# A change to a kernel

A Trainium2 kernel in raw Bass. Each change is traced through the code before it is run; then its result is given, and at the end why.

## The inputs

From the reference program:

~~~python
D_MODEL = 1024
BATCH = 1
SEQ = 512
DEPTH = 1
NSA_HEADS = 8
NSA_KV_GROUPS = 2
NSA_HPG = NSA_HEADS // NSA_KV_GROUPS
NSA_HEAD_DIM = 64
CMP_BLOCK = 32
CMP_STRIDE = 16
CMP_HIDDEN = 256
SLC_BLOCK = 64
SLC_COUNT = 16
WINDOW = 512
Q_BLOCK = 128
ROPE_THETA = 500000.0
ROPE_DIM = NSA_HEAD_DIM // 4
RET_HEADS = 4
RET_HEAD_DIM = 128
RET_CHUNK = 128
RET_ROT_BASE = 10000.0
MLP_HIDDEN = 4 * D_MODEL
NORM_EPS = 1e-6
NEG = -1e30
BIG = 1e30
NSA_Q_W = NSA_HEADS * NSA_HEAD_DIM
NSA_KV_W = NSA_KV_GROUPS * NSA_HEAD_DIM
RET_W = RET_HEADS * RET_HEAD_DIM
IN_SIZES = (NSA_Q_W, NSA_KV_W, NSA_KV_W, NSA_KV_W, NSA_KV_W, NSA_KV_W, NSA_KV_W, 3 * NSA_HEADS,
            RET_W, RET_W, RET_W, RET_W, D_MODEL, D_MODEL)
IN_WIDTH = sum(IN_SIZES)
CHUNK = 64
HEAD_DIM = 64
FOX_HEADS = 8
DSA_HEADS = 8
IDX_HEADS = 8
IDX_DIM = 32
TOPK_MAX = 256
ROPE_FRACTION = 4
D_FF = 2816
N_SUBLAYERS = 3
FOX_WIDTH = FOX_HEADS * HEAD_DIM
DSA_WIDTH = DSA_HEADS * HEAD_DIM
D_IN = sum(IN_SIZES_2)
def setup_inputs(seed=0):
    out = dict(first_inputs(seed))
    for name, value in second_inputs(seed + 1).items():
        if name != "x":
            out[name + "_2"] = value
    return out
def setup_inputs(seed=0):
    import zlib
    import numpy as np
    out = dict(_drawn_inputs(seed))
    spreads = {}
    factors = {'norm_mix': 3.777,
     'cmp_pos_k': 8.0,
     'cmp_pos_v': 3.876,
     'norm_mlp': 3.072,
     'norm_final': 2.802,
     'ada_b_2': 3.493,
     'norm_g_2': 4.241,
     'fox_f_bias_2': 64.0,
     'fox_qk_g_2': 8.0,
     'dsa_qk_g_2': 8.0}
    for name, (base, spread) in spreads.items():
        noise = np.random.default_rng([zlib.crc32(name.encode()), seed]).standard_normal(out[name].shape)
        drawn = base * np.exp(spread * noise) if base else spread * noise
        out[name] = jnp.asarray(drawn.astype(out[name].dtype))
    for name, factor in factors.items():
        out[name] = (out[name] * factor).astype(out[name].dtype)
    return out
~~~

## The kernel

This version passes the check below. Parts that the changes do not touch are left out, as marked.

~~~python
import math
from contextlib import ExitStack
import numpy as np
import concourse.bass as bass
from concourse import mybir
F32 = mybir.dt.float32
F32R = mybir.dt.float32r
I32 = mybir.dt.int32
ALU = mybir.AluOpType
ACT = mybir.ActivationFunctionType
AX = mybir.AxisListType.X
P = 128
S = 512
NT = S // P
D = 1024
KD = D // P
# ... lines 17 to 22 left out
MAGIC = 12582912.0
# ... lines 24 to 31 left out
C_ID, C_MEAN, C_HD128, C_HD64, C_PN, C_PR, C_PI, C_CAUSAL, C_ADM, C_CMP, C_MISC = [i * P for i in range(11)]
C_AV = C_MISC
C_INV = C_MISC + NT
C_EPS = C_INV + 4
C_EPS2 = C_EPS + 1
C_END = C_EPS2 + 1
# ... lines 38 to 50 left out
def proj_blocks():
    rope = lambda t, i, trig, perm, scale=1.0: ("rope", t, i, trig, perm, scale)
    nsa = [("B", W1["q"] + 128 * b, 256, True, [rope("qT", 2 * b + c, 0, C_PN, 0.125) for c in range(2)]) for b in range(2)]
# ... lines 54 to 56 left out
    rq = [("B", W1["rq"] + 256 * b, 128, False, [rope("rqT", 2 * b + c, 1, C_PR) for c in range(2)]) for b in range(2)]
    rk = [("B", W1["rk"] + 256 * b, 128, False,
# ... lines 59 to 89 left out
def mix_kernel(nc, T, out):
    with ExitStack() as ctx:
        def sem(name):
            return ctx.enter_context(nc.semaphore(name))
        base = 16512
        used = [base]
        def sb(name, shape, dt=F32, at=None):
            size = int(np.prod(shape[1:])) * 4
            if at is None:
                at = used[0]
                used[0] += (size + 31) // 32 * 32
                assert used[0] <= 229344, used[0]
            return nc.alloc_sbuf_tensor_at(name, list(shape), dt, offset=at)
        KB = 1024
# ... lines 104 to 109 left out
        R = used[0]
# ... lines 111 to 143 left out
        rowS = sb("rowS", [P, NT, 48], F32, R + 43 * KB)
        FThl = sb("FThl", [P, S], F32R, R + 44 * KB)
# ... lines 146 to 150 left out
        mixhi2 = sb("mixhi2", [P, KD, S], F32R, R)
        O2 = {"a": (t4("foxhi", 0, 4, F32R), t4("foxlo", 8, 4, F32R)),
              "b": (t4("dsahi", 16, 4, F32R), t4("dsalo", 24, 4, F32R))}
        trig = sb("trig", [P, 2, 2, S])
        cst = sb("cst", [P, C_END])
# ... lines 156 to 158 left out
        geff = sb("geff", [P, 24])
        foxb = sb("foxb", [8, 1])
        st = sb("st", [P, 4, S])
        tmp = sb("tmp", [P, 4, S])
        rstd = sb("rstd", [P, S])
        gtil, gsq, gfin = sb("gtil", [P, 8]), sb("gsq", [P, 8]), sb("gfin", [P, 8])
        early, root = sb("early", [P, 8]), sb("root", [P, 6, NT])
        hidrow = rstd[:, :].rearrange("p (v n) -> p v n", v=2)
# ... lines 167 to 172 stand in the diff
        twice = sb("twice", [8, P])
        cmask = sb("cmask", [P, S])
        nmax, ssum, rcpg = sb("nmax", [P, 4, 4]), sb("ssum", [P, 4, 4]), sb("rcpg", [P, 4, 4])
        posf = tmp[:, 3, :]
        SQUARES = [st[:, k, :] for k in range(4)] + [tmp[:, k, :] for k in range(4)]
        late_a, late_b, late_c = t4("late_a", 24), t4("late_b", 48), t4("late_c", 56)
        LATE = ([late_b[:, k, :] for k in range(4)] + [late_c[:, k, :] for k in range(4)],
                [late_a[:, k, :] for k in range(4)] + [late_c[:, k, :] for k in range(4)])
        blkf = tmp[:, 2:4, :].rearrange("p a n -> p (a n)")[:, 0:CMP_S * 62].rearrange("p (s c) -> p s c", s=CMP_S)
        gsig2 = sb("gsig2", [P, 2, S], F32, used[0])
# ... lines 183 to 186 left out
        P3 = [st, tmp, trig[:, :, :, :].rearrange("p a b n -> p (a b) n")]
# ... lines 188 to 192 left out
        ps = ctx.enter_context(nc.psum_tensor("ps", [P, 8, S], F32))
        col = lambda c, n=1: cst[:, c:c + n]
        ident = cst[:, C_ID:C_ID + P]
        def ada_slot(u):
            return trig[:, u % ADA_SLOTS, :, :].rearrange("p a n -> p (a n)")
        def modsum(b):
            return (Pb, PT)[b % 2][:, :, :].rearrange("p a n -> p (a n)")
        w_landed = [sem(f"w_landed{i}") for i in range(SLOTS)]
        w_hi = sem("w_hi")
        w_split = sem("w_split")
        w_used = sem("w_used")
        ld_x = [sem(f"ld_x{t}") for t in range(NT)]
        ld_rest, ld_misc = sem("ld_rest"), sem("ld_misc")
        x_summed = sem("x_summed")
        ld_cst, ld_rows, ld_pos, ld_dmat, ld_w2 =  (sem(n) for n in ("ld_cst", "ld_rows", "ld_pos",
                                                                          "ld_dmat", "ld_w2"))
        ld_wsm = sem("ld_wsm")
        wsm_hi, wsm_ready = sem("wsm_hi"), sem("wsm_ready")
        x_turned, x_ready = sem("x_turned"), sem("x_ready")
        vec_turned, vec_ready, vec_scaled = sem("vec_turned"), sem("vec_ready"), sem("vec_scaled")
        cond_sig, cond_ready = sem("cond_sig"), sem("cond_ready")
# ... lines 214 to 219 stand in the diff
        n_sq, n_sum, n_root, n_t, n_hi, h_ready = (sem(n) for n in ("n_sq", "n_sum", "n_root", "n_t", "n_hi", "h_ready"))
        dve = sem("dve_chain")
        act = sem("act_chain")
        pj_mm, pj_ev, pj_post, pj_root, pj_dve, pj_silu = (sem(n) for n in ("pj_mm", "pj_ev", "pj_post", "pj_root",
                                                                             "pj_dve", "pj_silu"))
        rt_qk, rt_sd, rt_pv, rt_ev, rt_sum, rt_root, rt_rcp, rt_m, rt_o, rt_hi, rt_done = (
            sem(n) for n in ("rt_qk", "rt_sd", "rt_pv", "rt_ev", "rt_sum", "rt_root", "rt_rcp", "rt_m", "rt_o", "rt_hi", "rt_done"))
        cm_shift, cm_blk, cm_sig, cm_hid, cm_turn, cm_hidT, cm_out, cm_done = (
            sem(n) for n in ("cm_shift", "cm_blk", "cm_sig", "cm_hid", "cm_turn", "cm_hidT", "cm_out", "cm_done"))
        f_z, f_e, f_l, f_scan, f_copied, f_hi, f_ready = (sem(n) for n in ("f_z", "f_e", "f_l", "f_scan",
                                                                            "f_copied", "f_hi", "f_ready"))
        ix_mm, ix_relu, ix_acc = sem("ix_mm"), sem("ix_relu"), sem("ix_acc")
        mx_ready, ix_sel = sem("mx_ready"), sem("ix_sel")
        dn_done = sem("dn_done")
        up_mm, up_relu, up_t, up_hi, up_ready = (sem(n) for n in ("up_mm", "up_relu", "up_t", "up_hi", "up_ready"))
        ff_g, ff_u, ff_sig, ff_m1, ff_m2, ff_hi, ff_ready = (sem(n) for n in ("ff_g", "ff_u", "ff_sig", "ff_m1", "ff_m2",
                                                                              "ff_hi", "ff_ready"))
        y_turned, y_ready, y_stored = sem("y_turned"), sem("y_ready"), sem("y_stored")
        BL = dict(zip(("nsa", "rq", "rk", "rvg", "fox", "dsa"), proj_blocks()))
        PLAN = {name: plan_projection(b) for name, b in BL.items()}
        G0, P0, R0, SL0 = {}, {}, {}, {}
        g = p = r = sl = 0
        n_out = {"A": 4, "G": 2, "B": 2, "K": 6}
        for name, blocks in BL.items():
            G0[name], P0[name], R0[name], SL0[name] = g, p, r, sl
            g += sum(n_out[b[0]] for b in blocks)
            p += sum(len(t) for t in PLAN[name][1])
            r += sum(k == "ms" for t in PLAN[name][1] for k, _ in t)
            sl += sum(c[0] == "silu" for b in blocks if b[0] == "B" for c in b[4])
        PEND = dict(zip(BL, [*list(P0.values())[1:], p]))
        GEND = dict(zip(BL, [*list(G0.values())[1:], g]))
        post_event, last_event = {}, {}
        for name in BL:
            p = P0[name]
            for turn in PLAN[name][1]:
                for kind, v in turn:
                    post_event[name, kind, v] = p
# ... lines 257 to 260 left out
        for name in BL:
            for v in range(len(PLAN[name][0])):
                SLOT_FREE[name, v] = slot_event.get(v % 4, -1) + 1
                slot_event[v % 4] = last_event[name, v]
        MS_EVENT = {}
        n_ms = {}
        for name in BL:
            for turn in PLAN[name][1]:
                for kind, v in turn:
                    if kind == "ms":
# ... lines 271 to 276 stand in the diff
        for name, blocks in BL.items():
            g, s = G0[name], AT[name]
            for b in blocks:
                s += {"A": 2, "B": 2, "K": 1, "G": 0}[b[0]]
                for x in range(n_out[b[0]]):
                    if b[0] != "G" and x == {"A": 3, "B": 1, "K": 3}[b[0]]:
                        OUT_DONE[g] = (w_used, s)
                    else:
# ... lines 285 to 297 left out
        for d, name in enumerate(X_BEFORE_DOWN):
# ... lines 299 to 312 left out
        SELECTED = [0, 0, 4, 12, 20, 27, 34, 40, 46, 57, 68, 78, 88, 96, 102, 102, 102, 102, 102]
        at_qk, at_max, at_exp, at_nrm, at_tr, at_pt, at_pv, at_hi, at_done = (
            {ph: sem(f"{ph}_{w}") for ph in ("nsa", "fd")} for w in ("qk", "max", "exp", "nrm", "tr", "pt", "pv", "hi", "done"))
        mb_g, mb_p, mb_sig, mb_m = (sem(n) for n in ("mb_g", "mb_p", "mb_sig", "mb_m"))
        ma_g, ma_p, ma_sig, ma_m, ma_t, ma_hi = (sem(n) for n in ("ma_g", "ma_p", "ma_sig", "ma_m", "ma_t", "ma_hi"))
        masks_ready = sem("masks_ready")
# ... lines 319 to 341 left out
        def _(sp):
# ... lines 343 to 379 left out
            def load_rows(name, w, k0):
                s0 = AT[name]
                K = DOWN_K[name]
# ... lines 383 to 464 left out
        def _(pool):
# ... lines 466 to 474 left out
            def lows(start, end):
# ... lines 476 to 497 left out
        def _(pe):
# ... lines 499 to 506 left out
            def turn_vectors():
# ... lines 508 to 510 left out
                pe.transpose(ps[:, 3, 0:V2_N], rows[0:V2_N, P:2 * P], cst[0:V2_N, C_ID:C_ID + V2_N]).then_inc(vec_turned, 1)
# ... lines 512 to 529 left out
            def idle(n, count):
# ... lines 531 to 533 left out
                hi, _ = slab(s, 8)
                for _ in range(count):
                    pe.matmul(ps[:, 1, :], hi[:, 0, :], whi[:, s % SLOTS, 0:S], start=True, stop=True)
            def token_sums(src, bank, first, last):
                for t in range(NT):
                    mm = pe.matmul(ps[:, bank, t:t + 1], src[:, t * P:t * P + P], cst[:, C_MEAN:C_MEAN + 1],
# ... lines 540 to 550 left out
                pe.wait_ge(lt_rcp, e + 1)
                spread(1 + e, 7).then_inc(lt_all, 1)
            def projection(name, hn):
                chunks, turns = PLAN[name]
                s, g = AT[name], G0[name]
                p, v = P0[name], 0
                out_of = []
                blocks = BL[name]
# ... lines 559 to 564 stand in the diff
                for n in range(len(blocks) + 2):
                    if n < len(blocks):
                        b = blocks[n]
                        if b[0] == "B":
                            banks = [bank(g + c) for c in range(2)]
                            for q in range(2):
                                pe.wait_ge(w_split, s + 1)
                                hi, lo = slab(s)
                                for x in range(8):
# ... lines 574 to 578 left out
                                    mm = three(ps[:, banks[c], :], hi[:, k, cc], lo[:, k, cc], hhi[:, kk, :], hlo[:, kk, :],
# ... lines 580 to 584 left out
                            for c in range(2):
                                if b[4][c][0] in ("rope", "norm", "normrope"):
                                    out_of.append(g + c)
                            g += 2
                        elif b[0] == "A":
                            banks = [bank(g + t) for t in range(NT)]
                            for q in range(2):
                                pe.wait_ge(w_split, s + 1)
                                hi, lo = slab(s)
# ... lines 594 to 618 left out
                        else:
                            pe.wait_ge(w_split, s + 1)
                            hi, lo = slab(s, KD)
# ... lines 622 to 640 left out
                    for kind, v in turns[n]:
                        c = chunks[v]
                        if p >= 4:
                            pe.wait_ge(pj_dve, p - 3)
                        if kind == "ms":
                            pe.wait_ge(pj_ev, out_of[v] + 1)
                            m = post_ms(name, v)
                            pe.matmul(ps[:, 4 + p % 4, :], cst[:, C_HD64:C_HD64 + P], SQ[m % 4], start=True, stop=True)\
                              .then_inc(pj_post, 1)
                        else:
                            if c[0] == "rope":
                                pe.wait_ge(pj_ev, out_of[v] + 1)
# ... lines 653 to 658 stand in the diff
            def head_sum(h):
                pe.wait_ge(rt_ev, h + 1)
                pe.matmul(ps[:, 3 + h % 2, :], cst[:, C_HD128:C_HD128 + P], SQ[h], start=True, stop=True).then_inc(rt_sum, 1)
            def retention():
                def pv(x):
                    h, j = x // NT, x % NT
                    pe.wait_ge(rt_sd, x + 1)
                    if j == 0 and h >= 2:
                        pe.wait_ge(rt_root, h - 1)
                    pe.matmul(ps[:, 3 + h % 2, j * P:S], rv[:, j, h * P:h * P + P], tmp[:, x % 4, 0:S - j * P],
                              start=j == 0, stop=j == NT - 1).then_inc(rt_pv, 1)
                pe.wait_ge(pj_dve, PEND["rvg"])
                pe.wait_ge(pj_ev, GEND["rvg"])
                for x in range(16 + 2):
                    if x < 16:
# ... lines 674 to 676 left out
                        pe.matmul(ps[:, x % 3, 0:S - j * P], rkT[:, h, j * P:j * P + P], rqT[:, h, j * P:S],
# ... lines 678 to 682 left out
            def compress_hidden(kv):
                name = ("cmpk", "cmpv")[kv]
                pe.wait_ge(cm_blk, kv + 1)
                pe.wait_ge(pj_ev, GEND[("rq", "rk")[kv]])
                for q in range(4):
                    s = AT[name] + q
                    pe.wait_ge(w_split, s + 1)
                    hi, lo = slab(s)
# ... lines 691 to 695 left out
            def compress_out():
                pe.wait_ge(cm_hid, 2)
                pe.wait_ge(ld_w2, 32)
                pe.wait_ge(pj_dve, PEND["rvg"])
# ... lines 700 to 734 left out
            def branch(name, d, k0, k1, outs, outs_ready):
# ... lines 736 to 750 left out
                hi, lo = slab(s)
# ... lines 752 to 761 left out
            def nsa_attention():
                def score_pair(u, p):
                    i, cc, b = UNITS1[u]
                    n, x = WIDTH1[u], 4 * u + 2 * p
                    if x >= 2:
                        pe.wait_ge(at_exp["nsa"], x - 1)
                    for g in range(2):
                        rows_ = slice(64 * g, 64 * g + 64)
                        k = kcmpT[rows_, 0:32] if b == 0 else kvT[rows_, 1 + b, 0:n]
                        pe.matmul(ps[:, (x + g) % 3, 0:k.shape[-1]], qT[rows_, 2 * cc + p, i * P:(i + 1) * P], k,
                                  start=True, stop=True).then_inc(at_qk["nsa"], 1)
                def turn(u, j):
# ... lines 774 to 801 left out
                for r in range(n + 2):
# ... lines 803 to 805 left out
                    half = (nb + 1) // 2
# ... lines 807 to 817 left out
            def mix_last(name, outs, outs_ready):
                s = AT[name]
                b4, b8 = (4, 8) if name[-1] == "2" else (0, 0)
                for n in range(4):
                    for c in range(2):
                        pe.wait_ge(*((ma_sig, b8 + 2 * (n - 1) + c + 1) if n else (mb_m, b8 + 6 + c + 1)))
                    for q in range(2):
                        pe.wait_ge(w_split, s + 1)
                        hi, lo = slab(s)
# ... lines 827 to 836 left out
                    hi, lo = slab(s)
# ... lines 838 to 855 left out
            def fd_attention():
# ... lines 857 to 876 left out
                def turn(u, j):
# ... lines 878 to 928 left out
            def down(name, ahi, alo, ready, ready0, banks_free):
                K, s0 = DOWN_K[name], AT[name]
                def one(k, i=None, j=0):
# ... lines 932 to 941 left out
                    hi, lo = slab(s, KD)
# ... lines 943 to 964 left out
                for m in range(KD):
                    for k in last:
                        hi, lo = slab(s0 + k, KD)
# ... lines 968 to 972 left out
            def up(h):
                s0, u0 = AT[f"up{h}"], 16 * h
                def blocks(i, first=False, before=()):
                    for b in range(2):
                        for q in range(2):
# ... lines 978 to 981 left out
                            hi, lo = slab(s0 + j)
# ... lines 983 to 999 left out
                turn = lambda b: lambda: turn_modulation(b)
# ... lines 1001 to 1004 left out
            def ffn_up(f, h, hn):
# ... lines 1006 to 1008 left out
                def blocks(i, first=False, before=()):
                    for w, done, free in ((0, ff_g, ff_m1), (1, ff_u, ff_m2)):
                        for q in range(2):
# ... lines 1012 to 1015 left out
                            hi, lo = slab(s0 + j)
# ... lines 1017 to 1033 left out
                if f == 0 and h == 0:
                    turn = lambda b: lambda: turn_modulation(b)
# ... lines 1036 to 1110 left out
        def _(sc):
            def high(s, i=None, per=SLOTS):
# ... lines 1113 to 1122 left out
                if i is None and s < 4:
                    sc.activation(by_head(whi, slot, 0), by_group(raw, slot, 0), ACT.Copy)
                    sc.activation(by_head(whi, slot, 1), by_group(raw, slot, 1), ACT.Copy).then_inc(w_hi, 1)
                else:
                    sc.activation(whi[:, slot, :], raw[:, slot, :], ACT.Copy).then_inc(w_hi, 1)
# ... lines 1128 to 1135 left out
            def norm(n, late=()):
                if n == 0:
# ... lines 1138 to 1146 left out
                    sc.activation(root[:, 0, :], early[:, 1:1 + NT], ACT.Sqrt, bias=col(C_EPS), scale=1.0 / D).then_inc(n_root, 1)
                    for m in (7, 6, 5, 4):
                        sc.wait_ge(x_turned, KD - m)
                        sc.activation(xT[:, m, :], ps[:, m, :], ACT.Copy).then_inc(x_ready, 1)
                    sc.wait_ge(vec_turned, 1)
                    sc.activation(vec[:, :], ps[:, 2, 0:P], ACT.Copy).then_inc(vec_ready, 1)
                    sc.wait_ge(vec_turned, 2)
                    sc.activation(vec2[:, :], ps[:, 3, 0:V2_N], ACT.Copy).then_inc(vec_ready, 1)
# ... lines 1155 to 1172 left out
                for m in range(KD):
# ... lines 1174 to 1179 left out
                    else:
                        sc.activation(hhi[:, m, :], st[:, 2 + m % 2, :], ACT.Copy).then_inc(n_hi, 1)
            def plain_highs(n, late):
                for m in range(KD):
                    sc.wait_ge(x_ready, X_BEFORE_NORM[n] + m + 1)
                    sc.activation(hhi[:, m, :], xT[:, m, :], ACT.Identity, scale=GAIN[n][:, m:m + 1]).then_inc(n_hi, 1)
# ... lines 1186 to 1190 left out
            def projection(name, hooks={}):
# ... lines 1192 to 1195 left out
                for n in range(len(BL[name]) + 2):
                    if n in hooks:
                        hooks[n]()
                    if n < len(BL[name]):
                        b = BL[name][n]
                        if b[0] == "K":
# ... lines 1202 to 1204 left out
                            for t in range(NT):
                                sc.wait_ge(*OUT_DONE[g])
                                sc.activation(dvrow[:, t, :], ps[:, g % 4, 64:128], ACT.Copy)
                                sc.activation(dkrow[:, t, :].rearrange("p (a d) -> p a d", a=2),
                                              ps[:, g % 4, 0:64].unsqueeze(1).broadcast_to([P, 2, 64]), ACT.Copy)\
                                  .then_inc(pj_ev, 1)
                                g += 1
                        for c in (b[4] if b[0] in "BK" else ()):
                            sc.wait_ge(*OUT_DONE[g])
                            o = ps[:, g % 4, :]
                            if c[0] == "copy":
                                sc.activation(BUF[c[1]][:, c[2], :], o, ACT.Copy).then_inc(pj_ev, 1)
                            elif c[0] == "silu":
                                if silu - 2 >= SL0[name]:
                                    sc.wait_ge(pj_silu, silu - 1)
                                sc.activation(Pb[:, silu % 2, :], o, ACT.Copy)
                                sc.activation(PT[:, silu % 2, :], o, ACT.Sigmoid).then_inc(pj_ev, 1)
                                silu += 1
                            else:
                                if SLOT_FREE[name, v]:
                                    sc.wait_ge(pj_dve, SLOT_FREE[name, v])
                                scale = c[5] if c[0] == "rope" else 1.0
                                a = sc.activation(st[:, v % 4, :], o, ACT.Copy, scale=scale)
                                if c[0] != "rope":
                                    if msq >= 4:
# ... lines 1230 to 1235 stand in the diff
                        if b[0] == "A":
                            for t in range(NT):
                                sc.wait_ge(*OUT_DONE[g])
                                sc.activation(BUF[b[3][0]][:, t, b[3][1]:b[3][1] + 256], ps[:, g % 4, 0:256], ACT.Copy)\
                                  .then_inc(pj_ev, 1)
                                g += 1
                        if b[0] == "G":
                            w = b[1]
                            sc.wait_ge(*OUT_DONE[g])
                            sc.activation(narrowT[0:w, :], ps[0:w, g % 4, :], ACT.Copy).then_inc(pj_ev, 1)
# ... lines 1246 to 1249 left out
                            else:
                                sc.activation(rowS[:, :, :], rows_of, ACT.Copy).then_inc(pj_ev, 1)
                            g += 2
                    for kind, _ in turns[n]:
                        if kind == "ms":
                            sc.wait_ge(pj_post, p + 1)
                            sc.activation(SQ[root % 4], ps[:, 4 + p % 4, :], ACT.Sqrt, bias=col(C_EPS)).then_inc(pj_root, 1)
                            root += 1
                        p += 1
                    if n < len(BL[name]):
# ... lines 1260 to 1262 left out
            def retention_high(h):
                sc.wait_ge(rt_o, h + 1)
                sc.activation(O1["b"][0][:, h, :], rkT[:, h, :], ACT.Copy).then_inc(rt_hi, 1)
            def retention():
                for h in range(4):
# ... lines 1268 to 1271 left out
                    sc.activation(SQ[h], ps[:, 3 + h % 2, :], ACT.Sqrt, bias=col(C_EPS)).then_inc(rt_root, 1)
            def shift_dmas(kv):
                for g in range(2):
                    src = kvT[64 * g:64 * g + 64, kv, :]
                    sc.dma_start(kshift[0:64, g, :], src).then_inc(cm_shift, 16)
                    sc.dma_start(kshift[64:128, g, 0:S - 1], src[:, 1:S]).then_inc(cm_shift, 16)
            def nsa_attention():
                def exponentials(u, p):
                    for g in range(2):
                        h = 2 * p + g
                        x = 4 * u + h
                        sc.wait_ge(at_max["nsa"], x + 1)
                        if u >= 3 and h == 0:
                            sc.wait_ge(at_tr["nsa"], TURNS1[u - 2])
                        sc.activation(P3[u % 3][:, h, 0:WIDTH1[u]], ps[:, x % 3, 0:WIDTH1[u]], ACT.Exp, scale=-1.0,
                                      bias=nmax[:, u % 4, h:h + 1], accum_out=ssum[:, u % 4, h:h + 1]).then_inc(at_exp["nsa"], 1)
                def copy_turned(u, j):
                    t, nk = TURNS1[u] + j, min(P, WIDTH1[u])
                    sc.wait_ge(at_tr["nsa"], t + 1)
                    if t >= 4:
                        sc.wait_ge(at_pv["nsa"], t - 3)
                    else:
                        sc.wait_ge(rt_m, t + 1)
                    sc.activation(SQ[t % 4][0:nk, :], ps[0:nk, 3 + t % 2, :], ACT.Copy).then_inc(at_pt["nsa"], 1)
                def outputs(i):
                    sc.wait_ge(at_pv["nsa"], TURNS1[6 * i + 6])
                    sc.activation(O1["a"][0][:, :, i * P:(i + 1) * P], ps[:, 5, :].rearrange("p (c n) -> p c n", c=4),
                                  ACT.Copy).then_inc(at_hi["nsa"], 1)
                n = len(UNITS1)
                for r in range(n + 2):
# ... lines 1302 to 1304 left out
                    half = (nb + 1) // 2
# ... lines 1306 to 1312 left out
                    if r < n:
# ... lines 1314 to 1316 left out
                        if step == 1:
# ... lines 1318 to 1320 left out
                            sc.activation(branch_gate("mixb1", m, c), ps[:, 6 + c, :], ACT.Tanh, scale=0.5).then_inc(mb_sig, 1)
                outputs(3)
            def mix_last(name, hi):
                b8 = 8 if name[-1] == "2" else 0
                for n in range(4):
# ... lines 1326 to 1332 left out
                    for c in range(2):
                        sc.wait_ge(ma_t, b8 + 2 * n + c + 1)
                        sc.activation(hi[:, 2 * n + c, :], tmp[:, c, :], ACT.Copy).then_inc(ma_hi, 1)
# ... lines 1336 to 1401 left out
            def forget_keys():
                sc.wait_ge(f_copied, 1)
                sc.activation(FThl[:, :], ps[:, 5, :], ACT.Copy).then_inc(f_hi, 1)
            def up(h):
                u0 = 16 * h
                counts, unit = ((MOD_UP0, ADA_SLOTS), (MOD_UP1, 24 + ADA_SLOTS))[h]
                for n in range(16):
# ... lines 1409 to 1418 left out
                    if h == 0 and n == 14:
                        sc.wait_ge(lt_all, 1)
                        sc.activation(rstd[:, :], ps[:, 7, :], ACT.Copy).then_inc(root_ready, 1)
                    sc.wait_ge(up_t, u0 + n + 1)
                    sc.activation(hidhi[:, n, :], tmp[:, n % 4, :], ACT.Copy).then_inc(up_hi, 1)
# ... lines 1424 to 1432 left out
            def ffn_up(f, h):
                u0 = 22 * f + 12 * h
                def chunks(i, units=(0, 0)):
# ... lines 1436 to 1446 left out
                    for c in range(2):
# ... lines 1448 to 1450 left out
                        sc.activation(o, tmp[:, 2 + c, :], ACT.Copy).then_inc(ff_hi, 1)
# ... lines 1452 to 1454 left out
                if f == 0 and h == 0:
                    for i in range(6):
# ... lines 1457 to 1460 left out
                        elif i == 3:
                            sc.wait_ge(lt_sum, 2)
                            sc.activation(root[:, 2, :], ps[:, 6, 0:NT], ACT.Sqrt, bias=col(C_EPS)).then_inc(lt_root, 1)
                        elif i == 5:
                            sc.wait_ge(lt_all, 2)
                            sc.activation(rstd[:, :], ps[:, 7, :], ACT.Copy).then_inc(root_ready, 1)
# ... lines 1467 to 1474 left out
            sc.dma_start(cst[:, 0:C_HD128], T["consts"][:, 0:C_HD128]).then_inc(ld_cst, 16)
            for t in range(NT):
                sc.dma_start(xrow[:, t, :], T["x"][0, t * P:(t + 1) * P, :]).then_inc(ld_x[t], 16)
            with nc.allow_non_contiguous_dma(reason="9 narrow columns"):
                sc.dma_start(cst[:, C_MISC:C_END], T["consts"][:, C_MISC:C_END]).then_inc(ld_misc, 16)
# ... lines 1480 to 1486 left out
            for at, v in ((V2_FQ, T["fox_qk_g_2"][0]), (V2_DQ, T["dsa_qk_g_2"][0])):
                for half in range(2):
                    sc.dma_start(rows[at:at + 2, P + 64 * half:P + 64 * half + 64], v).then_inc(ld_rows, 16)
            sc.dma_start(foxb[:, :], T["fox_f_bias_2"][0].rearrange("(h a) -> h a", a=1)).then_inc(ld_rows, 16)
            sc.dma_start(posi[:, :], T["positions"].broadcast_to([P, S])).then_inc(ld_pos, 16)
            sc.dma_start(cst[:, C_HD128:C_MISC], T["consts"][:, C_HD128:C_MISC]).then_inc(ld_rest, 16)
# ... lines 1493 to 1508 left out
            def sines(table):
                for f in range(2):
                    sc.wait_ge(trig_arg, 4 * table[1] + 2 * table[0] + f + 1)
                    sc.activation(trig[:, table[0], f, :], trig[:, table[0], f, :], ACT.Sin).then_inc(trig_ready, 1)
            def compress_sigmoids(kv):
                name = ("cmpk", "cmpv")[kv]
                for q in range(4):
# ... lines 1516 to 1526 stand in the diff
            projection("rk")
            compress_sigmoids(1)
            sc.dma_start(dmat[:, :, :], T["decay"].rearrange("p (h n) -> p h n", h=4)).then_inc(ld_dmat, 16)
            projection("rvg")
            retention()
            nsa_attention()
            sc.wait_ge(wsm_ready, 1)
            win2 = T["w_in_2"][0].rearrange("(k p) n -> p k n", p=P)
            sc.wait_ge(pj_ev, GEND["nsa"])
# ... lines 1536 to 1548 left out
            sc.dma_start(posi[:, :], T["positions_2"].broadcast_to([P, S])).then_inc(ld_pos, 16)
# ... lines 1550 to 1567 left out
            for t in range(NT):
                for b in range(2):
                    sc.wait_ge(y_turned, 2 * t + b + 1)
                    sc.activation(xrow[:, t, 512 * b:512 * b + 512], ps[:, 2 * t + b, :], ACT.Copy).then_inc(y_ready, 1)
        @block.vector
        def _(v_):
            ve = v_
            chain = [0]
            def link(ins):
                chain[0] += 1
                ins.then_inc(dve, 1)
                ve.wait_ge(dve, chain[0])
# ... lines 1580 to 1611 left out
            def add_squares(n, m):
# ... lines 1613 to 1616 left out
                ve.tensor_tensor(SQUARES[m], SQUARES[m - 1], SQUARES[m], ALU.add).then_inc(n_add, 1)
            def plain_low(n, m):
                ve.wait_ge(n_hi, 8 * H_NORM[n] + m + 1)
                ve.scalar_tensor_tensor(out=hlo[:, m, :], in0=xT[:, m, :], scalar=GAIN[n][:, m:m + 1],
                                        in1=hhi[:, m, :].bitcast(F32), op0=ALU.mult, op1=ALU.subtract).then_inc(h_ready, 1)
            def late_add(e, m):
# ... lines 1623 to 1625 left out
                ve.tensor_tensor(LATE[e][m], LATE[e][m - 1], LATE[e][m], ALU.add).then_inc(lt_add, 1)
            def late_root(e):
                if e == 0:
                    ve.wait_ge(lt_sum, 1)
                    link(ve.tensor_scalar(root[:, 1, :], ps[:, 6, 0:NT], col(C_EPS), None, ALU.add))
                else:
                    ve.wait_ge(lt_root, 1)
                ve.reciprocal(root[:, 1 + e, :], root[:, 1 + e, :]).then_inc(lt_rcp, 1)
            def final_norm():
                ve.wait_ge(root_ready, 2)
# ... lines 1636 to 1665 stand in the diff
                        hooks[n]()
                    if n < len(BL[name]):
                        b = BL[name][n]
                        if b[0] == "B":
                            for c in range(2):
                                if b[4][c][0] == "silu":
                                    ve.wait_ge(pj_ev, g + c + 1)
                                    ve.tensor_tensor(srg[:, b[4][c][2], :], Pb[:, silu % 2, :], PT[:, silu % 2, :],
# ... lines 1674 to 1679 stand in the diff
                            r = SQ[root % 4]
                            ve.wait_ge(pj_root, root + 1)
                            link(ve.reciprocal(r, r))
                            dst = BUF[c[1]][:, c[2], :] if c[0] == "norm" else st[:, v % 4, :]
                            gc = QKG[c[3]]
                            ve.scalar_tensor_tensor(out=dst, in0=st[:, v % 4, :], scalar=vec2[:, gc:gc + 1], in1=r,
                                                    op0=ALU.mult, op1=ALU.mult).then_inc(pj_dve, 1)
# ... lines 1687 to 1693 stand in the diff
                            if p >= 1:
                                ve.wait_ge(pj_dve, p)
                            link(ve.tensor_tensor(tmp[:, 0, :], st[:, v % 4, :], trig[:, tb, 0, :], ALU.mult))
                            link(ve.tensor_tensor(tmp[:, 1, :], ps[:, 4 + p % 4, :], trig[:, tb, 1, :], ALU.mult))
                            ve.tensor_tensor(BUF[c[1]][:, c[2], :], tmp[:, 0, :], tmp[:, 1, :], ALU.add)\
                              .then_inc(pj_dve, 1)
                        p += 1
            def retention():
# ... lines 1702 to 1704 left out
                for h in range(4):
                    for j in range(NT):
                        n = S - j * P
# ... lines 1708 to 1716 left out
            def compress_blocks(kv):
# ... lines 1718 to 1729 left out
                ve.tensor_tensor(blklo[:, :, :], blkf, blkhi[:, :, :].bitcast(F32), ALU.subtract).then_inc(cm_blk, 1)
# ... lines 1731 to 1741 left out
            def nsa_attention():
                def maxima(u, p):
                    for g in range(2):
                        h = 2 * p + g
                        ve.wait_ge(at_qk["nsa"], 4 * u + h + 1)
                        if u >= 4 and h == 0:
                            ve.wait_ge(at_exp["nsa"], 4 * (u - 3))
# ... lines 1749 to 1751 left out
                        ve.tensor_tensor_reduce(scores, scores, mask, -1.0, -2.0 * NEG, ALU.add, ALU.min,
                                                nmax[:, u % 4, h:h + 1]).then_inc(at_max["nsa"], 1)
                def normalise(u):
# ... lines 1755 to 1757 left out
                    ve.wait_ge(at_exp["nsa"], 4 * u + 4)
# ... lines 1759 to 1761 left out
                    for h in range(4):
                        w = P3[u % 3][:, h, 0:WIDTH1[u]]
                        ins = ve.tensor_scalar(w, w, q[:, h:h + 1], None, ALU.mult)
                    ins.then_inc(at_nrm["nsa"], 1)
                def outputs(i):
                    ve.wait_ge(at_hi["nsa"], i + 1)
                    hi, lo = (t[:, :, i * P:(i + 1) * P] for t in O1["a"])
                    ve.tensor_tensor(lo, ps[:, 5, :].rearrange("p (c n) -> p c n", c=4), hi.bitcast(F32), ALU.subtract)\
                      .then_inc(at_done["nsa"], 1)
                def branch_b(d):
# ... lines 1772 to 1776 left out
                    ve.scalar_tensor_tensor(out=partb[:, 2 * n + c, :], in0=branch_gate("mixb1", n, c), scalar=1.0, in1=ps[:, 6 + c, :],
                                            op0=ALU.add, op1=ALU.mult).then_inc(mb_m, 1)
                ve.wait_ge(masks_ready, 1)
                ve.wait_ge(pj_ev, GEND["nsa"])
# ... lines 1781 to 1796 left out
            def mix_last(name, part, hi, lo):
                b8 = 8 if name[-1] == "2" else 0
                for n in range(4):
# ... lines 1800 to 1805 left out
                    for c in range(2):
                        ve.wait_ge(ma_m, b8 + 2 * n + c + 1)
                        ve.scalar_tensor_tensor(out=tmp[:, c, :], in0=part[2 * n + c], scalar=0.5, in1=tmp[:, c, :],
                                                op0=ALU.mult, op1=ALU.add).then_inc(ma_t, 1)
# ... lines 1810 to 1813 left out
            def fd_attention():
# ... lines 1815 to 1828 left out
                def normalise(u):
# ... lines 1830 to 1832 left out
                    for h in range(4):
                        w = P3[u % 3][:, h, 0:BLOCKS2[u] * P]
                        ins = ve.tensor_scalar(w, w, q[:, h:h + 1], None, ALU.mult)
                    ins.then_inc(at_nrm["fd"], 1)
                def outputs(o):
                    i = 3 - o if o < 4 else o - 4
                    ve.wait_ge(at_hi["fd"], o + 1)
                    hi, lo = (t[:, :, i * P:(i + 1) * P] for t in O2["ab"[o // 4]])
# ... lines 1841 to 1851 left out
                for r in range(n + 2):
                    if r >= 4 and r % 2 == 0:
                        outputs(r // 2 - 2)
                    half = (SELECTED[r] + SELECTED[r + 1]) // 2
# ... lines 1856 to 1892 left out
            def index_sums(u):
# ... lines 1894 to 1897 left out
                for a, h in enumerate(heads):
                    r, iw = rel[u % 2][:, a % 2, a // 2 * n:a // 2 * n + n], rowS[:, i, 40 + h:41 + h]
                    if h == 0:
                        ins = ve.tensor_scalar(w, r, iw, None, ALU.mult)
                    else:
                        ve.wait_ge(ix_acc, SUMS[u] + a)
                        ins = ve.scalar_tensor_tensor(out=w, in0=r, scalar=iw, in1=w, op0=ALU.mult, op1=ALU.add)
# ... lines 1905 to 1938 left out
            def modulation(start, end):
                for u in range(start, end):
# ... lines 1941 to 1943 left out
                    if k == 0:
                        if b >= 2:
                            ve.wait_ge(mod_turned, b - 1)
                        ins = ve.tensor_scalar(total, w, c, None, ALU.mult)
                    else:
                        ve.wait_ge(mod_added, u)
                        ins = ve.scalar_tensor_tensor(out=total, in0=w, scalar=c, in1=total, op0=ALU.mult, op1=ALU.add)
                    ins.then_inc(mod_added, 1)
            def modulation_sum(b):
                ve.wait_ge(mod_turned, b + 1)
                ins = ve.tensor_reduce(mod[:, KD * b:KD * b + KD],
                                       ps[:, 4:6, :].rearrange("p a (m n) -> p (a m) n", n=P), AX, ALU.add)
                ins.then_inc(mod_summed, 1)
# ... lines 1957 to 2034 left out
            def ffn(f, scale):
                for h in range(2):
# ... lines 2037 to 2040 left out
                    down(f"f{f + 1}down{h}", scale, 4 if f == 0 and h == 1 else None)
            def split_small(b):
# ... lines 2043 to 2046 left out
                ve.tensor_tensor(wsmlo[:, :, 0:n], wsm[:, :, 0:n], wsmhi[:, :, 0:n].bitcast(F32), ALU.subtract)\
                  .then_inc(wsm_ready, 1)
            ve.wait_ge(ld_cst, 16)
            copy_x((3, 2))
            norm(0)
            ve.wait_ge(cond_sig, 1)
            ve.tensor_tensor(vec[:, V_C:V_C + 8], vec[:, V_C:V_C + 8], geff[:, 0:8], ALU.mult).then_inc(cond_ready, 1)
            trig_tables(0)
            ve.wait_ge(ld_rest, 16)
            ve.memset(cmask[:, 0:S - P], 0.0)
# ... lines 2057 to 2062 stand in the diff
            compress_blocks(1)
            projection("rk", 0)
            compress_hidden(1)
            projection("rvg", 0)
            compress_out()
            retention()
            nsa_attention()
            mix_last("mixa1", [partb[:, k, :] for k in range(KD)], mixhi1, [mixlo1[:, k, :] for k in range(KD)])
# ... lines 2071 to 2081 left out
            projection("fox", 4)
            projection("dsa", 4, {1: forget})
# ... lines 2084 to 2090 left out
def constants():
# ... lines 2092 to 2097 left out
    for at, width, rot in ((C_PN, 64, 16), (C_PR, 128, 128), (C_PI, 32, 8)):
        half = rot // 2
# ... lines 2100 to 2117 left out
    for n, (inv, width) in enumerate(((inverse(500000.0, 16), 64), (inverse(10000.0, 128), 128), (inverse2(16), 64),
                                      (inverse2(8), 32))):
        half = len(inv)
# ... lines 2121 to 2148 left out
~~~

## The check

Each version is built for the chip and then run in the instruction-level simulator with its race detector on. The run must end, and the outputs must be finite and agree with the reference within bounds. A version can fail by a data race, a semaphore race, a deadlock, NaN or inf, wrong values, a read of memory that it has not written, or a refusal by the build. The simulator fills memory that was never written with NaN and refuses most reads of bytes that still belong to an earlier tile.

## Change 1, to the kernel above

~~~diff
--- before.py
+++ after.py
@@ -167,6 +167,9 @@
         narrowT = rstd
         Pb = sb("Pb", [P, 2, S])
         posi = sb("posi", [P, S], I32, used[0])
+        ropehi = sb("ropehi", [P, 2, S], F32R, used[0] - 4 * KB)
+        ropelo = sb("ropelo", [P, 2, S], F32R, used[0])
+        permr = sb("permr", [P, 2 * P], F32R, R + 28 * KB)
         PT = sb("PT", [P, 2, S])
         SQ = [Pb[:, 0, :], Pb[:, 1, :], PT[:, 0, :], PT[:, 1, :]]
         selr = sb("selr", [P, 8], F32R)
@@ -214,6 +217,7 @@
         ada_landed = [sem(f"ada_landed{i}") for i in range(ADA_SLOTS)]
         mod_added, mod_turned, mod_summed = (sem(n) for n in ("mod_added", "mod_turned", "mod_summed"))
         trig_arg, trig_ready = sem("trig_arg"), sem("trig_ready")
+        rope_perm, rope_hi, rope_lo = sem("rope_perm"), sem("rope_hi"), sem("rope_lo")
         n_add, n_rcp, n_all = sem("n_add"), sem("n_rcp"), sem("n_all")
         lt_sq, lt_add, lt_sum, lt_root, lt_rcp, lt_all = (sem(n) for n in ("lt_sq", "lt_add", "lt_sum", "lt_root", "lt_rcp", "lt_all"))
         gf_sq, root_ready, dn_scaled = sem("gf_sq"), sem("root_ready"), sem("dn_scaled")
@@ -271,6 +275,20 @@
                         n_ms[name, v] = len(MS_EVENT)
                         MS_EVENT[len(MS_EVENT)] = post_event[name, kind, v]
         post_ms = lambda name, v: n_ms[name, v]
+        TWO_PASS = ("nsa", "rq", "rk")
+        N_ROPE, ROPE_SLOT, ROPE_BANK, ROPE_OUT, SLOT_TURNED = {}, {}, {}, {}, {}
+        turned = {}
+        for name in TWO_PASS:
+            v, g = 0, G0[name]
+            for b in BL[name]:
+                for c, chunk in enumerate(b[4] if b[0] == "B" else ()):
+                    if chunk[0] == "rope":
+                        N_ROPE[name, v], ROPE_SLOT[name, v], ROPE_BANK[name, v] = len(N_ROPE), c, (g + c) % 4
+                        SLOT_TURNED[name, v] = turned.get(c, 0)
+                        ROPE_OUT[g + c] = N_ROPE[name, v]
+                        turned[c] = post_event[name, "perm", v] + 1
+                        v += 1
+                g += n_out[b[0]]
         N_ROW_DMAS = 13
         OUT_DONE = {}
         mm = 0
@@ -559,6 +577,8 @@
                 def bank(x):
                     if x >= 4:
                         pe.wait_ge(pj_ev, x - 3)
+                    if x - 4 in ROPE_OUT:
+                        pe.wait_ge(rope_lo, ROPE_OUT[x - 4] + 1)
                     if name in after_compress and x < G0[name] + 4 and x % 4 == 0:
                         pe.wait_ge(cm_hid, after_compress[name])
                     return x % 4
@@ -653,6 +673,16 @@
                             else:
                                 pe.wait_ge(pj_dve, post_event[name, "ms", v] + 1)
                             perm = c[4] if c[0] == "rope" else c[5]
+                            if name in TWO_PASS:
+                                pe.wait_ge(rope_lo, N_ROPE[name, v] + 1)
+                                if N_ROPE[name, v] == 0:
+                                    pe.wait_ge(rope_perm, 1)
+                                turn, half = permr[:, perm - C_PN:perm - C_PN + P], ROPE_SLOT[name, v]
+                                pe.matmul(ps[:, 4 + p % 4, :], turn, ropehi[:, half, :], start=True, stop=False)
+                                pe.matmul(ps[:, 4 + p % 4, :], turn, ropelo[:, half, :], start=False, stop=True)\
+                                  .then_inc(pj_post, 1)
+                                p += 1
+                                continue
                             pe.matmul(ps[:, 4 + p % 4, :], cst[:, perm:perm + P], st[:, v % 4, :], start=True, stop=True)\
                               .then_inc(pj_post, 1)
                         p += 1
@@ -1230,6 +1260,11 @@
                                         sc.wait_ge(pj_dve, MS_EVENT[msq - 4] + 1)
                                     a = sc.activation(SQ[msq % 4], o, ACT.Square)
                                     msq += 1
+                                if name in TWO_PASS:
+                                    if SLOT_TURNED[name, v]:
+                                        sc.wait_ge(pj_post, SLOT_TURNED[name, v])
+                                    sc.activation(ropehi[:, ROPE_SLOT[name, v], :], o, ACT.Copy, scale=scale)\
+                                      .then_inc(rope_hi, 1)
                                 a.then_inc(pj_ev, 1)
                                 v += 1
                             g += 1
@@ -1516,11 +1551,13 @@
                     high(AT[name] + SLOTS + q)
                 sc.wait_ge(w_used, AT[name] + 4)
                 sc.activation(hidrow[0:62, kv, :], ps[0:62, 0, 0:256], ACT.Sigmoid).then_inc(cm_sig, 1)
-            projection("nsa", {2: lambda: [sines((tb, 0)) for tb in range(2)]})
+            sc.wait_ge(ld_rest, 16)
+            sc.activation(permr[:, :], cst[:, C_PN:C_PN + 2 * P], ACT.Copy).then_inc(rope_perm, 1)
+            projection("nsa", {2: lambda: sines((0, 0))})
             sc.wait_ge(pj_dve, PEND["nsa"])
             sc.wait_ge(pj_ev, GEND["nsa"])
             shift_dmas(0)
-            projection("rq")
+            projection("rq", {1: lambda: sines((1, 0))})
             sc.wait_ge(cm_blk, 1)
             shift_dmas(1)
             compress_sigmoids(0)
@@ -1636,30 +1673,51 @@
                 for m in range(KD):
                     ve.scalar_tensor_tensor(out=xT[:, m, :], in0=xT[:, m, :], scalar=vec[:, V_FINAL + m:V_FINAL + m + 1],
                                             in1=rstd[:, :], op0=ALU.mult, op1=ALU.mult).then_inc(x_ready, 1)
+            def rope_lows(name, v0, v1):
+                scales = [c[5] for c in PLAN[name][0]]
+                for v in range(v0, v1):
+                    x, half = N_ROPE[name, v], ROPE_SLOT[name, v]
+                    ve.wait_ge(rope_hi, x + 1)
+                    o = ps[:, ROPE_BANK[name, v], :]
+                    hi = ropehi[:, half, :].bitcast(F32)
+                    if scales[v] == 1.0:
+                        ins = ve.tensor_tensor(ropelo[:, half, :], o, hi, ALU.subtract)
+                    else:
+                        ins = ve.scalar_tensor_tensor(out=ropelo[:, half, :], in0=o, scalar=scales[v], in1=hi,
+                                                      op0=ALU.mult, op1=ALU.subtract)
+                    ins.then_inc(rope_lo, 1)
             def trig_tables(b):
                 ve.wait_ge(ld_pos, 16 * (b + 1))
                 ve.wait_ge(ld_misc, 16)
                 if b == 1:
                     ve.wait_ge(ff_ready, 12)
                 link(ve.tensor_copy(posf, posi[:, :]))
+                if b == 0:
+                    rope_lows("nsa", 0, 2)
+                    trig_table(b, 0)
+                    rope_lows("nsa", 2, 4)
+                else:
+                    trig_table(b, 0)
+                    trig_table(b, 1)
+            def trig_table(b, tb):
                 c1, c2 = 6.28125, 1.934051513671875e-03
                 c3 = 2 * math.pi - c1 - c2
                 ang, k = tmp[:, 0, :], tmp[:, 1, :]
-                for tb in range(2):
-                    link(ve.tensor_scalar(ang, posf, col(C_INV + 2 * b + tb), None, ALU.mult))
-                    for f in range(2):
-                        r = trig[:, tb, f, :]
-                        link(ve.tensor_scalar(k, ang, 1 / (2 * math.pi), 0.25 if f == 0 else 0.0, ALU.mult, ALU.add))
-                        link(ve.tensor_scalar(k, k, MAGIC, MAGIC, ALU.add, ALU.subtract))
-                        link(ve.scalar_tensor_tensor(out=r, in0=k, scalar=-c1, in1=ang, op0=ALU.mult, op1=ALU.add))
-                        link(ve.scalar_tensor_tensor(out=r, in0=k, scalar=-c2, in1=r, op0=ALU.mult, op1=ALU.add))
-                        link(ve.scalar_tensor_tensor(out=r, in0=k, scalar=-c3, in1=r, op0=ALU.mult, op1=ALU.add))
-                        link(ve.tensor_scalar(r, r, math.pi / 2 if f == 0 else 0.0, 3.1415925, ALU.add, ALU.min))
-                        ve.tensor_scalar(r, r, -3.1415925, None, ALU.max).then_inc(trig_arg, 1)
+                link(ve.tensor_scalar(ang, posf, col(C_INV + 2 * b + tb), None, ALU.mult))
+                for f in range(2):
+                    r = trig[:, tb, f, :]
+                    link(ve.tensor_scalar(k, ang, 1 / (2 * math.pi), 0.25 if f == 0 else 0.0, ALU.mult, ALU.add))
+                    link(ve.tensor_scalar(k, k, MAGIC, MAGIC, ALU.add, ALU.subtract))
+                    link(ve.scalar_tensor_tensor(out=r, in0=k, scalar=-c1, in1=ang, op0=ALU.mult, op1=ALU.add))
+                    link(ve.scalar_tensor_tensor(out=r, in0=k, scalar=-c2, in1=r, op0=ALU.mult, op1=ALU.add))
+                    link(ve.scalar_tensor_tensor(out=r, in0=k, scalar=-c3, in1=r, op0=ALU.mult, op1=ALU.add))
+                    link(ve.tensor_scalar(r, r, math.pi / 2 if f == 0 else 0.0, 3.1415925, ALU.add, ALU.min))
+                    ve.tensor_scalar(r, r, -3.1415925, None, ALU.max).then_inc(trig_arg, 1)
             def projection(name, table_base, hooks={}):
                 chunks, turns = PLAN[name]
                 p, root, silu = P0[name], R0[name], SL0[name]
                 g = G0[name]
+                lows = [0, 4 if name == "nsa" else 0]
                 first_perm = [True]
                 for n in range(len(BL[name]) + 2):
                     if n in hooks:
@@ -1674,6 +1732,11 @@
                                                      ALU.mult).then_inc(pj_silu, 1)
                                     silu += 1
                         g += n_out[b[0]]
+                        if name in TWO_PASS and b[0] == "B":
+                            k = sum(c[0] == "rope" for c in b[4])
+                            if lows[0] >= lows[1]:
+                                rope_lows(name, lows[0], lows[0] + k)
+                            lows[0] += k
                     for kind, v in turns[n]:
                         c = chunks[v]
                         if kind == "ms":
@@ -1687,7 +1750,7 @@
                             root += 1
                         else:
                             if first_perm[0]:
-                                ve.wait_ge(trig_ready, table_base + 4)
+                                ve.wait_ge(trig_ready, table_base + (2 if name == "nsa" else 4))
                                 first_perm[0] = False
                             tb = c[3] if c[0] == "rope" else c[4]
                             ve.wait_ge(pj_post, p + 1)
@@ -2057,6 +2120,8 @@
             ve.tensor_copy(cmask[:, S - P:S], col(C_CAUSAL, P)).then_inc(masks_ready, 1)
             split_small(0)
             projection("nsa", 0)
+            ve.wait_ge(pj_dve, PEND["nsa"])
+            trig_table(0, 1)
             compress_blocks(0)
             projection("rq", 0)
             compress_hidden(0)
~~~

### Trace

1. The diff, in order.
 - `ropehi` at `used[0] - 4 * KB`, `ropelo` at `used[0]`, `permr` at `R + 28 * KB`.
 - Semaphores `rope_perm`, `rope_hi`, `rope_lo`.
 - Tables `N_ROPE`, `ROPE_SLOT`, `ROPE_BANK`, `ROPE_OUT`, `SLOT_TURNED`.
 - PE `bank(x)` gains a `rope_lo` wait; the rope turn becomes two F32R matmuls into bank `4 + p % 4`.
 - ScalarE: a second read of each rope bank into `ropehi`, a `permr` copy, and the sines split between nsa and rq.
 - VectorE: `rope_lows`, `trig_table` split out, table 1 moved after nsa, trig threshold 2 for nsa.

2. Addresses. `Pb` is 2*512*4 = 4096 bytes, so `used[0] - 4 * KB` is exactly `Pb`; `PT` takes the next 4096, so `ropelo` is `PT`. The space counter does not move. `SQ` lives in these buffers, but the printed nsa, rq and rk chunks are ropes, and only non-rope chunks write `SQ`. `permr` is 256*4 = 1024 bytes, R+28K to R+29K. Most layout lines of the R region are left out, so what else lives there in these phases cannot be checked; `dsalo`, printed, covers it but belongs to a much later phase.

3. Does `ropelo` slot 0 destroy `posi`? Both start at `used[0]`. The only read for table set 0 is `link(ve.tensor_copy(posf, posi[:, :]))`, and `link` waits for completion before `rope_lows("nsa", 0, 2)`. The DMA had landed by `ld_pos`. Closed.

4. Slot reuse. v=0 and v=1 take slots 0 and 1 with `SLOT_TURNED` 0. v=2 takes slot 0 and waits `pj_post` for `post_event["nsa","perm",0] + 1`, an increment on the second matmul, the one reading `ropelo`. The first matmul, reading `ropehi`, precedes it; the Trainium skill states that matmuls complete in program order. VectorE overwrites `ropelo` only after the new `rope_hi`, which follows that wait. `turned` persists across names, so rq slot 0 waits for the last nsa slot-0 turn.

5. PSUM banks. `a` stays the `st` copy, so `pj_ev` rises before the `ropehi` read and the VectorE read finish. Can PE overwrite the bank? For x=4, `x - 4 in ROPE_OUT` gives `rope_lo` >= 1, and that increment sits on the VectorE read, itself behind `rope_hi`. Both readers are therefore finished. rvg's first outputs look up rk's in the same table. ScalarE and VectorE do not meet on one bank here, because `rope_lows` waits for `rope_hi`. The skill warns that even two reads of one bank and quadrant collide, so this wait is needed and is present.

6. compress_hidden uses bank 0, judging by `ps[0:62, 0, 0:256]`, and waits only `pj_ev` at the rq end. Could VectorE still be reading a rq bank? PE's projection issues every rq turn, each after `rope_lo` >= N_ROPE+1. The PE stream has passed all of them before a compress_hidden called after it. The call order on PE is left out; VectorE calls projection rq and then compress_hidden. The same reasoning covers rk.

7. Start of nsa for a cycle. VectorE copies `posf` and waits `rope_hi` 1 and 2. ScalarE n=0 produces these after `permr`. VectorE then raises `rope_lo` to 2, builds table 0 (`trig_arg` 1, 2) and waits `rope_hi` 3. ScalarE n=1, v=2, needs `pj_post` 1, from PE's turn of v=0, which needs `rope_lo` 1 and `rope_perm` 1. Both are available. Then hook 2 runs `sines((0, 0))`, giving `trig_ready` 2, and VectorE's first rope wants 0+2. Closed.

8. A middle trip. At n=2 VectorE would wait for `rope_hi` of block 2 before doing `turns[2]`, while ScalarE's v=4 waits `SLOT_FREE`, the VectorE rope of v=0. If v=0's turn stands in `turns[1]`, it is complete before that wait. If it stood in `turns[2]`, a cycle would follow. plan_projection is left out; `len(blocks) + 2` trips accommodate the two-stage normrope, and a plain rope has one stage, which suits one trip of delay. No printed line shows the cycle. PE's `pj_dve` p-3 with two ropes a block then asks only for ropes of earlier turns.

9. Table 1. It reads `posf` = `tmp[:, 3, :]` after all of nsa. Which writes touch that slice meanwhile? VectorE's rope uses tmp 0 and 1; `blkf` (tmp 2:4) is first written in compress_blocks(0), which comes after. The new `ve.wait_ge(pj_dve, PEND["nsa"])` orders the last rope's reads of tmp 0 and 1 before `ang` and `k` overwrite them. Every writer of `ang` and `k` is linked. ScalarE reaches rq hook 1, waiting `trig_arg` 3 and 4, which VectorE raises without needing rq. `trig_ready` becomes 4, and rq asks for 4. Table set 1 later counts 5 to 8 as before, since b=1 still builds both tables.

10. Operands and values. `permr` copies columns C_PN=512 to 767, covering C_PN and C_PR; perm - C_PN is 0 or 128. These columns arrive with `ld_rest`, awaited. Both matmul operands are F32R, N=512, one bank, start then stop. `ropelo` takes one PSUM input and one SBUF input, so the skill's limit of one PSUM tensor input per VectorE instruction holds. hi + lo restores `o*scale`; for qT the factor 0.125 is exact. `st`, still scaled, feeds the cosine product, so both halves of the rope agree.

11. End of life. rvg silu writes `Pb` and `PT` after `OUT_DONE` of rvg, a PE increment later in order than rk's last turns. `dmat` is loaded after compress_sigmoids(1), whose `w_used` wait also follows PE work after rk, as far as the printed order goes.

12. Weighing. The riskiest new access is VectorE's read of a projection bank, closed by `pe.wait_ge(rope_lo, ROPE_OUT[x - 4] + 1)`. The remaining doubts are the neighbours of `permr` and the turn delay, both in lines left out. No fault follows from the printed lines, so the forecast is that the version passes.

Verdict before the run: it passes the check (chance of passing: 77 in 100).

### Result

The version passed the check. It also gave the right result on a Trainium2 chip.

## Why change 1 passed

A near version failed with a data race:

~~~text
PsumBankConflict: PSUM bank conflict (core 0): PE WRITE(ps) and the earlier DVE READ(ps) both use PSUM bank 2, partitions 0-31, and nothing orders them: the earlier instruction is DVE instruction #62 and engine PE is only synchronized with DVE instructions through #58.
Prior Instruction I-13015 : DVE TensorTensor wait:S[rope_hi]>=6 out=[dt.float32r@ropelo_125_set:[[1024, 128], [1, 512]]] in=[dt.float32@ps_set+1024:[[4096, 128], [1, 512]], dt.float32@ropehi_124_set:[[1024, 128], [1, 512]]] op=AluOpType.subtract  update:S[rope_lo]++1
[cut]
~~~

From that version to this one:

~~~diff
--- before.py
+++ after.py
@@ -277,5 +277,5 @@
         post_ms = lambda name, v: n_ms[name, v]
         TWO_PASS = ("nsa", "rq", "rk")
-        N_ROPE, ROPE_SLOT, ROPE_BANK, SLOT_TURNED = {}, {}, {}, {}
+        N_ROPE, ROPE_SLOT, ROPE_BANK, ROPE_OUT, SLOT_TURNED = {}, {}, {}, {}, {}
         turned = {}
         for name in TWO_PASS:
@@ -286,4 +286,5 @@
                         N_ROPE[name, v], ROPE_SLOT[name, v], ROPE_BANK[name, v] = len(N_ROPE), c, (g + c) % 4
                         SLOT_TURNED[name, v] = turned.get(c, 0)
+                        ROPE_OUT[g + c] = N_ROPE[name, v]
                         turned[c] = post_event[name, "perm", v] + 1
                         v += 1
@@ -577,4 +578,6 @@
                     if x >= 4:
                         pe.wait_ge(pj_ev, x - 3)
+                    if x - 4 in ROPE_OUT:
+                        pe.wait_ge(rope_lo, ROPE_OUT[x - 4] + 1)
                     if name in after_compress and x < G0[name] + 4 and x % 4 == 0:
                         pe.wait_ge(cm_hid, after_compress[name])
@@ -2118,4 +2121,5 @@
             split_small(0)
             projection("nsa", 0)
+            ve.wait_ge(pj_dve, PEND["nsa"])
             trig_table(0, 1)
             compress_blocks(0)
~~~

The easiest place to break is the lifetime of a projection bank. `pj_ev` is incremented on `a`, the `st` copy, so it can reach `x - 3` while VectorE still has to read the same bank in `rope_lows`. PE could then start output x on it.

The line that holds it is `pe.wait_ge(rope_lo, ROPE_OUT[x - 4] + 1)`. That increment is carried by the VectorE instruction that reads the bank, which itself waited for `rope_hi` from ScalarE's second read. One wait therefore covers both late readers.

The near version lacked `ROPE_OUT` and this wait. Its message names a VectorE subtract behind `rope_hi>=6`, so N_ROPE 5. It reads `ps_set+1024`, which is bank 2, and increments `rope_lo`. PE's write to bank 2 was ordered with VectorE only through #58, and the read is #62. The PE instruction is not printed; it is likely the projection output four later.

The rule is in the message and in the Trainium skill's PSUM page: two engines on one bank and quadrant need an order.

The other added line, `ve.wait_ge(pj_dve, PEND["nsa"])`, guards `tmp` 0 and 1 before `trig_table(0, 1)`. The message does not concern it, and leaving it out alone was not run.

The trace in hindsight. The forecast was right. Step 5 decided it: `pj_ev` can rise before the two later reads, and `rope_lo` closes both. The near run shows that hazard for the VectorE read.

Step 6 is false where it says compress_hidden "waits only `pj_ev`": the code also waits `cm_blk` and, per slab, `w_split`. Its conclusion stands on the `rope_lo` waits of the rq turns, given the PE call order; `cm_blk` does not cover the rq reads, because `compress_blocks(0)` precedes `projection("rq", 0)` on VectorE.

Steps 2 (neighbours of `permr`, and the rk chunks, which it calls printed although their list is left out), 6 (PE call order), 8 (turn delay) and 11 (place of `dmat`) rested on left-out lines. The pass settles them for the simulator; the chip run gave the right result. Step 9 correctly named the second added wait.

To carry over. When a change adds a later reader of a PSUM bank on another engine, check that the wait before the bank's next matmul follows that new read, and not just an increment on an earlier reader.
